# A change to a kernel

A Trainium2 kernel in Tile. Each change is traced through the code before it is run; then its result is given, and at the end why.

## The inputs

From the reference program:

~~~python
D_MODEL = 1024
BATCH = 1
SEQ = 512
DEPTH = 1
CHUNK = 64
N_META = 16
Q_BLOCK = 128
D_MIX = D_MODEL
FOX_HEADS = 8
FOX_HEAD_DIM = 64
FOX_WIDTH = FOX_HEADS * FOX_HEAD_DIM
HG_HEADS = 4
HG_EXPAND = 128
HG_HEAD_V = (D_MIX - FOX_WIDTH) // HG_HEADS
HG_K = HG_HEADS * HG_EXPAND
HG_V = HG_HEADS * HG_HEAD_V
D_FF = -(-8 * D_MODEL // (3 * 256)) * 256
EPS = 1e-6
MASK_VALUE = -1e30
LOG_F_MIN = -30.0
IN_SIZES = (FOX_WIDTH, FOX_WIDTH, FOX_WIDTH, FOX_HEADS, HG_K, HG_K, HG_V, HG_V)
IN_COLS = sum(IN_SIZES)
DEPTH_2 = 2
GRID_W = 64
CTX_LEN = 256
N_MIXERS = 2
HEAD_DIM = 64
DA_HEADS = D_MODEL // (2 * HEAD_DIM)
NA_HEADS = D_MODEL // HEAD_DIM
NA_WIN_ROWS = 8
NA_WIN_COLS = 16
D_FF_2 = ((8 * D_MODEL + 3 * 256 - 1) // (3 * 256)) * 256
ROPE_THETA = 10000.0
_drawn_inputs = setup_inputs
def setup_inputs(seed=0):
    out = dict(first_inputs(seed))
    for name, value in second_inputs(seed + 1).items():
        if name != "x":
            out[name + "_2"] = value
    return out
def setup_inputs(seed=0):
    import zlib
    import numpy as np
    out = dict(_drawn_inputs(seed))
    spreads = {}
    factors = {'norm_mix_w': 3.626,
     'hgrn_norm_w': 6.253,
     'norm_ffn_w': 4.3,
     'norm_final_w': 2.773,
     'norm_mix_2': 6.58,
     'norm_ffn_2': 3.185,
     'da_lambda_q1_2': 4.394,
     'da_lambda_k1_2': 8.0,
     'da_subln_2': 5.378,
     'na_rpb_2': 56.538,
     'norm_final_2': 8.144}
    for name, (base, spread) in spreads.items():
        noise = np.random.default_rng([zlib.crc32(name.encode()), seed]).standard_normal(out[name].shape)
        drawn = base * np.exp(spread * noise) if base else spread * noise
        out[name] = __import__('jax').numpy.asarray(drawn.astype(out[name].dtype))
    for name, factor in factors.items():
        out[name] = (out[name] * factor).astype(out[name].dtype)
    return out
~~~

## The kernel

This version passes the check below. Parts that the changes do not touch are left out, as marked.

~~~python
from contextlib import ExitStack
from itertools import chain
import numpy as np
import concourse.bass as bass
import concourse.tile as tile
from concourse import mybir
F32 = mybir.dt.float32
F32R = mybir.dt.float32r
BF16 = mybir.dt.bfloat16
U8 = mybir.dt.uint8
I32 = mybir.dt.int32
AF = mybir.ActivationFunctionType
ALU = mybir.AluOpType
AX = mybir.AxisListType
PSUM = bass.MemoryType.PSUM
DRAM = bass.MemoryType.DRAM
D = 1024
KT = D // 128
T = 512
NT = T // 128
CTX = 256
NM = 16
TM = NM + T
FF = 2816
FT = FF // 128
FH = FT // 2
EPS = 1e-6
FOX_H = 8
HG_H = 4
LEVELS = (64, 32, 16, 8, 4, 2)
FPARTS = (8, 7, 7)
LAM_INIT = 0.8 - 0.6 * float(np.exp(-0.3 * 0))
NAK = CTX + 5 * 128
def f32(ap):
    return ap.bitcast(F32)
class Pool:
    def __init__(self, es, tc, name, bufs, space=None, side=None, **tags):
        kw = {"reuse_waits": "tile"} if space != DRAM else {}
        if space is not None:
            kw["space"] = space
        if side is not None:
            kw["side"] = side
        self.others = {}
        self.p, self.bufs, self.tags = es.enter_context(tc.tile_pool(name=name, bufs=bufs, **kw)), bufs, tags
    def tile(self, shape, dt, tag=None, name=None):
        tag = tag or name
        if tag in self.others:
            return self.others[tag].tile(shape, dt, tag, name)
        return self.p.tile(shape, dt, tag=tag, name=name, bufs=self.tags.get(tag, self.bufs))
class Kern:
    def __init__(self, ctx, tc, a, o):
        self.ctx, self.tc, self.nc, self.a, self.o = ctx, tc, tc.nc, a, o
        self.dmaq = 0
        self.const = Pool(ctx, tc, "const", 1)
        self.dram = Pool(ctx, tc, "dram", 1, DRAM)
        self.xnp = Pool(ctx, tc, "xn", 16)
        self.wp = Pool(ctx, tc, "w", 2, wraw=3)
        self.ps = Pool(ctx, tc, "ps", 1, PSUM, acc=2)
        self.pss, self.wx, self.wturn, self.due, self.rest = None, None, 0, [], []
        ctx.callback(lambda: self.pss.close())
        self.tmp = Pool(ctx, tc, "tmp", 4)
        self.small = Pool(ctx, tc, "small", 4)
    def scores_psum(self, **tags):
        if self.pss is not None:
            self.pss.close()
        self.pss = ExitStack()
        p = Pool(self.pss, self.tc, "pss", 1, PSUM, **tags)
        self.ps.others = {t: p for t in tags}
    def load(self, pool, name, ap, dt=F32, shape=None, **kw):
        t = pool.tile(list(shape or ap.shape), dt, name=name, **kw)
        self.nc.sync.dma_start(t, ap)
        return t
    def mm(self, out, lhsT, rhs, start, stop):
        self.nc.tensor.matmul(out, lhsT, rhs, start=start, stop=stop)
    def split_w(self, src, kt, cols, view=None):
        nc = self.nc
        raw = self.wp.tile([128, kt, cols], F32, tag="wraw", name="wraw")
        nc.sync.dma_start(raw if view is None else view(raw), src)
        pool = self.wp
        if self.wx is not None:
            self.wturn ^= 1
            pool = self.wx if self.wturn else self.wp
        hi = pool.tile([128, kt, cols], F32R, tag="whi", name="whi")
        nc.scalar.copy(hi, raw)
        lo = pool.tile([128, kt, cols], F32R, tag="wlo", name="wlo")
        nc.vector.tensor_tensor(out=lo, in0=raw, in1=f32(hi), op=ALU.subtract)
        return [hi[:, k] for k in range(kt)], [lo[:, k] for k in range(kt)]
    def mm3(self, out, wh, wl, xh, xl, first=True, last=True):
        n = len(wh)
        for k in range(n):
            self.mm(out, wh[k], xh[k], first and k == 0, False)
            self.mm(out, wh[k], xl[k], False, False)
            self.mm(out, wl[k], xh[k], False, last and k == n - 1)
    def split(self, hi, lo, src, scale=None):
        self.nc.scalar.copy(hi, src)
        return self.nc.vector.tensor_tensor(out=lo, in0=src, in1=f32(hi), op=ALU.subtract)
    def rsqrt(self, y, x):
        nc = self.nc
        u, p = (self.small.tile(list(x.shape), F32, tag=t, name=t) for t in ("rsq", "rsp"))
# ... lines 100 to 109 left out
    def mm_sum(self, out, tiles):
        for i, t in enumerate(tiles):
            self.mm(out, t, self.ones[:, 0:1], i == 0, i == len(tiles) - 1)
    def rstd_rows(self, psp, sq, n, count):
        nt = n // 128
        w = 128
        ps = psp.tile([128, 512], F32, tag="o", name="ps_ss")
        for i in range(nt):
            self.mm_sum(ps[:w, i:i + 1], [t[:, w * i:w * i + w] for t in sq])
        return self.rstd_bc(psp, ps[:w, :nt], w, nt, count)
    def rstd_bc(self, psp, ss, w, nt, count):
        nc, n = self.nc, w * nt
        ms = self.small.tile([w, nt], F32, tag="ms", name="ms")
        r = self.small.tile([w, nt], F32, tag="rstd", name="rstd")
        nc.vector.tensor_scalar(out=ms, in0=ss, scalar1=1.0 / count, scalar2=EPS, op0=ALU.mult, op1=ALU.add)
        self.rsqrt(r, ms)
        pb = psp.tile([128, 512], F32, tag="t", name="ps_rb")
        for i in range(nt):
            self.mm(pb[:, w * i:w * i + w], r[:, i:i + 1].broadcast_to([w, 128]), self.ident[:w, :w], True, True)
        return pb[:, :n]
    def add_sq(self, s, n, c0, c1):
        nc = self.nc
        for q, w in enumerate(s["sq"]):
            if n == 0 and c0 == 0:
                s["acc", q] = self.gp.tile([128, s["n"]], F32, tag=f"acc{q}{s['n']}", name="acc")
            if n == KT - 1:
                t = s["sq7", q, c0] = self.gp.tile([128, c1 - c0], F32, tag=f"sq7{q}{c1 - c0}", name="sq7")
            else:
                t = s["acc", q][:, c0:c1] if n == 0 else self.gp.tile([128, c1 - c0], F32, tag="sq", name="sq")
            nc.scalar.activation(out=t, in_=s["h"][n][:, c0:c1], func=AF.Square, scale=D ** -0.5 if w is None else w[:, n:n + 1])
            if 0 < n < KT - 1:
                acc = s["acc", q][:, c0:c1]
                s["add"] = nc.gpsimd.tensor_tensor(out=acc, in0=acc, in1=t, op=ALU.add)
    def seg_sq(self, seg, q=0):
        s, c0, c1 = seg
        return [s["acc", q][:, c0:c1], s["sq7", q, c0]]
    def norm_apply(self, hi, lo, h, rb, w, shift=None):
        nc = self.nc
        n = h.shape[-1]
        t = self.tmp.tile([128, n], F32, tag="t", name="nt")
        nc.vector.tensor_tensor(out=t, in0=h, in1=rb, op=ALU.mult)
        if shift is None:
            nc.scalar.activation(out=hi, in_=t, func=AF.Copy, scale=w)
            nc.vector.scalar_tensor_tensor(out=lo, in0=t, scalar=w, in1=f32(hi), op0=ALU.mult, op1=ALU.subtract)
        else:
            nc.scalar.activation(out=hi, in_=t, func=AF.Identity, scale=w, bias=shift)
            nc.vector.tensor_scalar(out=t, in0=t, scalar1=w, scalar2=shift, op0=ALU.mult, op1=ALU.add)
            nc.vector.tensor_tensor(out=lo, in0=t, in1=f32(hi), op=ALU.subtract)
    def setup(self):
        nc, a, c = self.nc, self.a, self.const
        self.ident = self.load(c, "ident", a["ident"])
        self.cols = self.load(c, "cols", a["cols"])
        self.identb = c.tile([128, 128], BF16, name="identb")
        nc.vector.tensor_copy(self.identb, self.ident)
        self.ones = c.tile([128, 1], F32, name="ones")
        nc.vector.memset(self.ones, 1.0)
        es = ExitStack()
        p = Pool(es, self.tc, "lam", 1)
        lam4 = self.load(p, "lam4", a["lam"])
        lj = p.tile([128, 2, 64], F32, name="lj")
        ls = self.small.tile([128, 4], F32, name="ls")
        nc.vector.tensor_tensor(out=lj, in0=lam4[:, 0:2], in1=lam4[:, 2:4], op=ALU.mult)
        nc.vector.tensor_reduce(out=ls[:, 0:2], in_=lj, axis=AX.X, op=ALU.add)
        nc.scalar.activation(out=ls[:, 0:2], in_=ls[:, 0:2], func=AF.Exp)
        self.nlam = c.tile([128, 1], F32, name="nlam")
        nc.vector.tensor_tensor(out=self.nlam, in0=ls[:, 1:2], in1=ls[:, 0:1], op=ALU.subtract)
        nc.vector.tensor_scalar(out=self.nlam, in0=self.nlam, scalar1=-LAM_INIT, scalar2=None, op0=ALU.add)
        self.subw = c.tile([128, 1], F32, name="subw")
        nc.vector.tensor_scalar(out=self.subw, in0=self.cols[:, 77:78], scalar1=1.0 - LAM_INIT, scalar2=None, op0=ALU.mult)
        es.close()
        self.scores_psum(s=3, t=2)
    def xtile(self, name, n=TM):
        p = self.cxp if n == CTX else self.xnp
        return p.tile([128, n], F32R, tag="x", name=name)
    def proj_c(self, psp, src, xh, xl, spans, w=None):
        wh, wl = w or self.split_w(src, KT, 128)
        outs = []
        for c0, c1 in spans:
            ps = psp.tile([128, 512], F32, tag="acc", name="ps_proj")
            self.mm3(ps[:, :c1 - c0], wh, wl, [x[:, c0:c1] for x in xh], [x[:, c0:c1] for x in xl])
            outs.append((ps[:, :c1 - c0], c0, c1))
        return outs
    def proj_t(self, psp, src, w, xh, xl, tiles):
        wh, wl = [], []
        for s in src:
            h, l = self.split_w(s, KT // 2, w)
            wh += h
            wl += l
        for ti, (t0, tn) in enumerate(tiles):
            ps = psp.tile([128, 512], F32, tag="acc", name="ps_v")
# ... lines 200 to 204 left out
    def block1_mix(self):
        nc, a, tc = self.nc, self.a, self.tc
        col = lambda n, w: self.cols[:, n:n + w]
        wmix = col(0, 8)
        psp = self.ps
        xh, xl = [self.xtile(f"xh{k}") for k in range(KT)], [self.xtile(f"xl{k}") for k in range(KT)]
        es = ExitStack()
        xp = Pool(es, tc, "b1s", 1)
        xt, hT = xp.tile([88, 6, D], F32, name="xt"), xp.tile([128, KT, TM], F32, name="hT")
        ws = []
        for i, (c0, c1) in enumerate(((0, 264), (264, TM))):
            for j in range(3 * i, 3 * i + 3):
                nc.sync.dma_start(xt[:, j], a["xt"][:, j])
            for j in ((0,), (2,))[i]:
                ws.append(self.split_w(a["w_in_c"][j], KT, 128))
            for k in range(0, KT, 4):
                nc.sync.dma_start(hT[:, k:k + 4, c0:c1], a["xT"][:, k:k + 4, c0:c1])
            if i == 0:
                ws.append(self.split_w(a["w_in_c"][1], KT, 128))
        ss, rb = self.small.tile([88, 6], F32, tag="xss", name="xss"), []
        for i in range(2):
            for j in range(3 * i, 3 * i + 3):
                junk = xp.tile([88, D], F32, name=f"xj{j}")
# ... lines 228 to 230 left out
                else:
                    nc.scalar.activation(out=junk, in_=xt[:, j], func=AF.Square, accum_out=ss[:, j:j + 1])
            rb.append(self.rstd_bc(psp, ss[:, 3 * i:3 * i + 3], 88, 3, D))
        for i, c in enumerate((slice(0, 264), slice(264, TM))):
            for k in range(KT):
                self.norm_apply(xh[k][:, c], xl[k][:, c], hT[:, k, c], rb[i], wmix[:, k:k + 1])
        es.close()
        self.ada_setup()
        full, lat = ((0, 264), (264, 528)), ((NM, TM),)
        proj = lambda i, spans: self.proj_c(psp, a["w_in_c"][i], xh, xl, spans)
        tiles = [(NM + 128 * i, 128) for i in range(NT)] + [(0, NM)]
        self.mh, self.ml = [None] * KT, [None] * KT
        mes = ExitStack()
        mp = Pool(mes, tc, "mix", 1, side="right")
        self.of = [mp.tile([128, T], F32, name=f"of{k}") for k in range(KT)]
        vst = mp.tile([128, NT + 1, FOX_H, 2, 64], F32R, name="vst")
        ffl = mp.tile([128, NT + 1, 8], F32, name="ffl")
        es = ExitStack()
        bp = Pool(es, tc, "h1", 1, side="right")
        ring = Pool(es, tc, "h1r", 2, side="right")
        lbr = col(40, 4)
        lbm = self.small.tile([128, 4], F32, name="lbm")
        nc.vector.tensor_tensor(out=lbm, in0=lbr, in1=lbr, op=ALU.subtract)
        lbe = self.small.tile([128, 4], F32, name="lbe")
        nc.scalar.activation(out=lbe, in_=lbm, func=AF.Exp)
        lbi = self.small.tile([128, 4], F32, name="lbi")
        nc.vector.reciprocal(out=lbi, in_=lbe)
        lbs = self.small.tile([128, 4], F32, name="lbs")
        nc.vector.tensor_tensor(out=lbs, in0=lbe, in1=lbi, op=ALU.mult)
        lb = bp.tile([128, 4], F32, name="lb")
        nc.vector.tensor_tensor(out=lb, in0=lbs, in1=lbs, op=ALU.subtract)
        oml = bp.tile([128, 4], F32, name="oml")
        nc.vector.tensor_scalar(out=oml, in0=lb, scalar1=-1.0, scalar2=1.0, op0=ALU.mult, op1=ALU.add)
        scanm = self.load(bp, "scanm", a["scanm"])
        lmaskf = self.load(bp, "lmaskf", a["lmask"])
        lmask = bp.tile([128, 512], U8, name="lmask")
        nc.vector.tensor_copy(lmask, lmaskf)
        hk, hb = [], []
        hlf = [bp.tile([128, TM], F32, name=f"hlf{h}") for h in range(HG_H)]
        hk = [bp.tile([128, TM], F32, name=f"hk{h}") for h in range(HG_H)]
        for hs, i in (((0, 1), 0), ((2,), 0), ((0, 1), 1), ((2,), 1), ((3,), 0), ((3,), 1)):
            if hs[0] == len(ws):
                ws.append(self.split_w(a["w_in_c"][3], KT, 128))
            c0, c1 = full[i]
            pss = [psp.tile([128, 512], F32, tag="acc" if h < 2 else "s", name="ps_proj")[:, :c1 - c0] for h in hs]
            for k in range(KT):
                for h, ps in zip(hs, pss):
                    self.mm3(ps, ws[h][0][k:k + 1], ws[h][1][k:k + 1], [xh[k][:, c0:c1]], [xl[k][:, c0:c1]], k == 0, k == KT - 1)
            for h, ps in zip(hs, pss):
                nc.scalar.activation(out=hlf[h][:, c0:c1], in_=ps, func=AF.Sigmoid)
                nc.scalar.activation(out=hk[h][:, c0:c1], in_=ps, func=AF.Sigmoid, scale=-1.0)
        for h, (lf, k0) in enumerate(zip(hlf, hk)):
# ... lines 283 to 285 left out
        def silu(i, scale):
            q = bp.tile([128, T], F32, name=f"hqg{i}")
            for ps, c0, c1 in proj(i, lat):
                s = ring.tile([128, T], F32, tag="sg", name="sg")
                nc.scalar.activation(out=s, in_=ps, func=AF.Sigmoid)
                nc.vector.scalar_tensor_tensor(out=q, in0=s, scalar=scale, in1=ps, op0=ALU.mult, op1=ALU.mult)
            return q
        hq = [silu(HG_H + h, 128 ** -0.5) for h in range(HG_H)]
        for h in range(HG_H):
            lf = hlf[h]
            nc.scalar.activation(out=lf, in_=lf, func=AF.Ln)
            nc.vector.tensor_scalar(out=lf, in0=lf, scalar1=-30.0, scalar2=None, op0=ALU.max)
            b = bp.tile([128, TM], F32, name=f"hb{h}")
            nc.vector.tensor_tensor_scan(out=b, data0=scanm, data1=lf, initial=0.0, op0=ALU.mult, op1=ALU.add)
            hb.append(b)
        hv = bp.tile([128, NT + 1, 512], F32, name="hv")
        for c in range(2):
            for ti, tn, ps in self.proj_t(psp, a["w_in_t"][c], 256, xh, xl, tiles):
                nc.scalar.copy(hv[:tn, ti, 256 * c:256 * c + 256], ps[:tn, :256])
        env = dict(bp=bp, ring=ring, psp=psp, lmask=lmask)
        for h in range(HG_H):
            self.hgrn_head(h, env, hq[h], hk[h], hb[h], hlf[h], hv, lambda: silu(2 * HG_H + h, 1.0))
        nc.gpsimd.memset(ffl[:, NT], 0.0)
        bias_f = col(44, 8)
        for c in (1, 0):
            w = 256 + 8 * c
            for ti, tn, ps in self.proj_t(psp, a["w_in_f"] if c else a["w_in_t"][2], w, xh, xl, tiles):
# ... lines 313 to 316 left out
                if c:
                    nc.vector.tensor_tensor(out=ffl[:tn, ti], in0=ps[:tn, 256:264], in1=bias_f[:tn], op=ALU.add)
        es.close()
        es = ExitStack()
        bp = Pool(es, tc, "f1", 1, side="right")
        ring = Pool(es, tc, "f1r", 2, side="right", qs=4, ks=4)
        self.res1 = ExitStack()
        rp = Pool(self.res1, tc, "b1h", 1)
        self.h1 = [rp.tile([128, T], F32, name=f"h{k}") for k in range(KT)]
# ... lines 326 to 328 left out
        fe = bp.tile([128, NT + 1, 8], F32, name="fe")
# ... lines 330 to 333 left out
        lfT = bp.tile([8, TM], F32, name="lfT")
        ps = psp.tile([128, 512], F32, tag="acc", name="ps_lf")
# ... lines 336 to 338 left out
        ps = psp.tile([128, 512], F32, tag="acc", name="ps_lfm")
        nc.tensor.transpose(ps[:8, :NM], ffl[:NM, NT], self.ident[:NM, :NM])
        nc.scalar.copy(lfT[:, :NM], ps[:8, :NM])
        one8 = bp.tile([8, TM], F32, name="one8")
        nc.gpsimd.memset(one8, 1.0)
        cT = bp.tile([8, TM], F32, name="cT")
        nc.vector.tensor_tensor_scan(out=cT, data0=one8, data1=lfT, initial=0.0, op0=ALU.mult, op1=ALU.add)
        nc.vector.tensor_scalar(out=cT, in0=cT, scalar1=-8.0, scalar2=None, op0=ALU.mult)
        cD = self.dram.tile([8, TM], F32, name="cD")
        nc.sync.dma_start(cD, cT)
        causal = self.load(bp, "causal", a["causal"])
        causalb = bp.tile([128, 128], BF16, name="causalb")
        nc.vector.tensor_copy(causalb, causal)
# ... lines 352 to 361 left out
        self.res_a(psp, a["w_out_c"], 4, [(s1, 0, T)])
        es.close()
        mes.close()
    def fox_proj(self, p, env):
        nc, ring = self.nc, env["ring"]
        qt = ring.tile([128, 2, T], F32R, tag="qt", name="qt")
        kt = ring.tile([128, 2, TM], F32R, tag="kt", name="kt")
        for ps, c0, c1 in env["proj"](12 + 2 * p, env["full"]):
            self.split(kt[:, 0, c0:c1], kt[:, 1, c0:c1], ps)
        for ps, c0, c1 in env["proj"](13 + 2 * p, env["lat"]):
            self.split(qt[:, 0], qt[:, 1], ps)
        job = []
        for e, qk in enumerate(self.stack_qk(ring, qt, kt)):
            h = 2 * p + e
            cb = ring.tile([128, TM], F32, tag="cb", name="cb")
            nc.sync.dma_start(cb, env["cD"][h:h + 1].broadcast_to([128, TM]))
            job.append((h, qk, cb))
        return job
    def stack_qk(self, ring, qt, kt, low=False):
        dma, out = self.nc.sync.dma_start, []
        for e in range(2):
            q = ring.tile([128, qt.shape[2]], F32R, tag="qs", name="qs")
            k = ring.tile([128, kt.shape[2]], F32R, tag="ks", name="ks")
            own, d = slice(64 * e, 64 * e + 64), 0 if low else 64 * e
            for u, s in enumerate((slice(d, d + 64), slice(64 - d, 128 - d))):
                dma(f32(q[s]), f32(qt[own, u]))
                dma(f32(k[s]), f32(kt[own, 0]))
            if low and e:
                kl = ring.tile([64, kt.shape[2]], F32R, tag="kl", name="kl")
                dma(f32(kl), f32(kt[own, 1]))
            else:
                kl = kt[own, 1]
            out.append((q, k, q[d:d + 64], kl))
        return out
    def mm_scores(self, out, qk, q, k, last=True):
        self.mm(out, qk[0][:, q], qk[1][:, k], True, False)
        self.mm(out, qk[2][:, q], qk[3][:, k], False, last)
    def fox_pair(self, job, env):
        nc = self.nc
        ring, psp = env["ring"], env["psp"]
        for h, qk, cb in job:
            p, e = divmod(h, 2)
            oT = self.of[p]
            pts = ring.tile([128, NT * NM + 128 * 10], F32, tag="foxp", name="foxp")
            pt = []
            for i in range(NT):
                nk = NM + 128 * (i + 1)
                off = NM * i + 64 * i * (i + 1)
                pi = pts[:, off:off + nk]
                pt.append(pi)
                cuts = (0, nk) if nk <= 512 else (0, 264, nk)
                mx = self.small.tile([128, 2], F32, tag="fmx", name="fmx")
                for j, (c0, c1) in enumerate(zip(cuts, cuts[1:])):
                    ps = psp.tile([128, 512], F32, tag="s", name="ps_s")
# ... lines 416 to 421 left out
                st = self.small.tile([128, 3], F32, tag="fst", name="fst")
# ... lines 423 to 428 left out
            po = psp.tile([128, 512], F32, tag="o", name="ps_o")
            for j in [NT] + list(range(NT)):
                r, c0, i0 = (NM, 0, 0) if j == NT else (128, NM + 128 * j, j)
                tp = psp.tile([128, 512], F32, tag="t", name="ps_t")
                for i in range(i0, NT):
                    nc.tensor.transpose(tp[:r, 128 * i:128 * i + 128], pt[i][:, c0:c0 + r], self.ident)
                ph = ring.tile([128, T], F32R, tag="ph", name="ph")
                pl = ring.tile([128, T], F32R, tag="pl", name="pl")
# ... lines 437 to 444 left out
    def out_split(self, k):
        self.mh[k], self.ml[k] = self.xtile(f"mh{k}", T), self.xtile(f"ml{k}", T)
        v = lambda t: t.rearrange("p (c r) -> p c r", r=8)
        self.split(v(self.mh[k]), v(self.ml[k]), self.of[k].rearrange("p (r c) -> p c r", r=8))
    def hgrn_head(self, h, env, q, k, b, lf, hv, gate):
        nc = self.nc
        ring, psp, bp = env["ring"], env["psp"], env["bp"]
        vs = slice(128 * h, 128 * h + 128)
        blk = lambda t: t[:, NM:].rearrange("p (n t) -> p n t", t=128)
        bB, qB, kB = blk(b), q.rearrange("p (n t) -> p n t", t=128), blk(k)
        at = ring.tile([128, NT, 128], F32, tag="at", name="at")
        nc.gpsimd.memset(at, 0.0)
        off = 0
        for m in LEVELS:
            ns = 64 // m
            b4, q4, k4 = (t.rearrange("p n (s u m) -> p (n s) u m", u=2, m=m) for t in (bB, qB, kB))
            e = ring.tile([128, NT * ns, 2, m], F32, tag="lv_e", name="lv_e")
# ... lines 462 to 465 left out
            qe = ring.tile([128, NT * ns, m], F32, tag="lv_q", name="lv_q")
            nc.vector.tensor_tensor(out=qe, in0=q4[:, :, 1], in1=e[:, :, 1], op=ALU.mult)
            ke = ring.tile([128, NT * ns, 2, m], F32, tag="lv_k", name="lv_k")
            nc.vector.tensor_tensor(out=ke, in0=k4, in1=e, op=ALU.mult)
            ps = psp.tile([128, 512], F32, tag="s", name="ps_a")
# ... lines 471 to 474 left out
            a4 = at.rearrange("p n (s u m) -> p n s u m", u=2, m=m)
            msk = env["lmask"][:, off:off + 64].rearrange("p (s m) -> p s m", m=m)
            off += 64
            for n in range(NT):
                nc.vector.copy_predicated(out=a4[:, n, :, 1], mask=msk, data=ps[:, 64 * n:64 * n + 64].rearrange("p (s m) -> p s m", m=m))
        e = ring.tile([128, NT, 64, 2], F32, tag="lv_e", name="lv_e2")
# ... lines 481 to 483 left out
        qe = ring.tile([128, NT, 64, 2], F32, tag="lv_q", name="lv_q2")
        ke = ring.tile([128, NT, 64, 2], F32, tag="lv_k", name="lv_k2")
# ... lines 486 to 490 left out
        ps = psp.tile([128, 512], F32, tag="s", name="ps_a2")
        for n in range(NT):
            fl = lambda t: t[:, n].rearrange("p s u -> p (s u)")
            self.mm(ps[:, 128 * n:128 * n + 128], fl(ke), fl(qe), True, True)
        nc.vector.copy_predicated(out=at, mask=env["lmask"][:, off:off + 128][:, None, :].broadcast_to([128, NT, 128]),
                                  data=ps.rearrange("p (n t) -> p n t", t=128))
        kd = ring.tile([128, TM], F32, tag="kd", name="kd")
# ... lines 498 to 502 left out
        qd = ring.tile([128, T], F32, tag="qd", name="qd")
        nc.scalar.activation(out=qd, in_=b[:, NM:], func=AF.Exp)
        dec = self.small.tile([128, NT], F32, tag="dec", name="dec")
        nc.vector.tensor_copy(dec, qd.rearrange("p (n t) -> p n t", t=128)[:, :, 127])
        nc.vector.tensor_tensor(out=qd, in0=qd, in1=q, op=ALU.mult)
        tp = psp.tile([128, 512], F32, tag="t", name="ps_kt")
# ... lines 509 to 511 left out
        ktk = ring.tile([128, 512], F32, tag="ktk", name="ktk")
        nc.scalar.copy(ktk[:, :384], tp[:, :384])
        nc.scalar.copy(ktk[:NM, 384:], tp[:NM, 384:])
        su = psp.tile([128, 512], F32, tag="t", name="ps_su")
# ... lines 516 to 518 left out
        st = ring.tile([128, NT, 128], F32, tag="st", name="st")
# ... lines 520 to 523 left out
        po = psp.tile([128, 512], F32, tag="o", name="ps_ho")
# ... lines 525 to 530 left out
        sq = self.tmp.tile([128, T], F32, tag="t", name="hsq")
        nc.scalar.activation(out=sq, in_=oh, func=AF.Square)
        rb = self.rstd_rows(psp, [sq], T, 128)
        hg = gate()
        nc.vector.tensor_tensor(out=oh, in0=oh, in1=rb, op=ALU.mult)
        nc.vector.scalar_tensor_tensor(out=oh, in0=oh, scalar=self.cols[:, 52:53], in1=hg, op0=ALU.mult, op1=ALU.mult)
    def res_a(self, psp, src, k0, segs):
        ks = [(k0 + k) % KT for k in range(6)]
        cuts = ((k0, KT), (0, k0 - 2)) if k0 else ((0, 6),)
        for n in range(KT):
            w = [self.split_w(src[n, :, c0:c1], c1 - c0, 128) for c0, c1 in cuts]
            wh, wl = ([t for x in w for t in x[u]] for u in range(2))
            for s, c0, c1 in segs:
                ps = psp.tile([128, 512], F32, tag="acc", name="ps_res")[:, :c1 - c0]
                self.mm3(ps, wh, wl, [s["oh"][k][:, c0:c1] for k in ks], [s["ol"][k][:, c0:c1] for k in ks])
                self.add_res(s, n, ps, c0, c1)
    def res_b(self, psp, src, k0, segs, after):
        ks = [(k0 + 6) % KT, (k0 + 7) % KT]
        w = [self.split_w(src[4 * i:4 * i + 4, :, ks[0]:ks[0] + 2].rearrange("n p k c -> p n k c"), KT, 128,
                          lambda t: t.rearrange("p (n k) c -> p n k c", k=2)) for i in range(2)]
        for s, c0, c1 in segs:
            for n in range(KT):
                wh, wl = (x[2 * (n % 4):2 * (n % 4) + 2] for x in w[n // 4])
                ps = psp.tile([128, 512], F32, tag="acc", name="ps_res")[:, :c1 - c0]
                self.mm3(ps, wh, wl, [s["oh"][k][:, c0:c1] for k in ks], [s["ol"][k][:, c0:c1] for k in ks])
                self.add_res(s, n, ps, c0, c1)
                self.add_sq(s, n, c0, c1)
            after((s, c0, c1))
    def add_res(self, s, n, ps, c0, c1):
        nc, h = self.nc, s["h"][n][:, c0:c1]
        if s["gate"] is None:
            nc.vector.tensor_tensor(out=h, in0=h, in1=ps, op=ALU.add)
        else:
            nc.vector.scalar_tensor_tensor(out=h, in0=ps, scalar=s["gate"][:, n:n + 1], in1=h, op0=ALU.mult, op1=ALU.add)
    def ffn(self, psp, parts, pool, wgu, wdn, segs, first, held, last, after, side=iter(())):
        nc = self.nc
        f0 = 0
        for part, kt in enumerate(parts):
            hp = pool(part)
            fh, fl = {}, {}
            for j in range(kt):
                wg = self.split_w(wgu[f0 + j, 0], KT, 128)
                wu = self.split_w(wgu[f0 + j, 1], KT, 128)
                for s, c0, c1 in (segs if part + j else first):
                    x = lambda q: [t[:, c0:c1] for t in s[q]]
                    pg = psp.tile([128, 512], F32, tag="acc", name="ps_g")[:, :c1 - c0]
                    self.mm3(pg, *wg, x("xh"), x("xl"))
                    pu = psp.tile([128, 512], F32, tag="s", name="ps_u")[:, :c1 - c0]
                    self.mm3(pu, *wu, x("xh"), x("xl"))
                    n, i = s["n"], (s["n"], j)
                    if i not in fh:
                        fh[i] = hp.tile([128, n], F32R, tag=f"fh{n}", name="fh")
                        fl[i] = hp.tile([128, n], F32R, tag=f"fl{n}", name="fl")
                    g = self.gp.tile([128, n], F32, tag=f"g{n}", name="g")[:, :c1 - c0]
# ... lines 585 to 592 left out
            for ns, over in [((n,), segs) for n in range(n0)] + [(tuple(range(n0, KT)), last)] * end:
                w = [self.split_w(wdn[part][n], kt, 128) for n in ns]
                for s, c0, c1 in over:
                    for n, (wh, wl) in zip(ns, w):
                        ps = psp.tile([128, 512], F32, tag="acc", name="ps_d")[:, :c1 - c0]
# ... lines 598 to 604 left out
    def norm_x(self, psp, seg, w, shift, late=False):
        s, c0, c1 = seg
        rb = self.rstd_rows(psp, self.seg_sq(seg), c1 - c0, 1)
        if self.due:
            self.norm_tiles(*self.due.pop(0))
        self.due.append((seg, rb, w, shift, range(6 if late else KT)))
        if late:
            self.rest.append((seg, rb, w, shift, range(6, KT)))
    def norm_tiles(self, seg, rb, w, shift, ks):
        s, c0, c1 = seg
        nh, nl = s.setdefault("nh", []), s.setdefault("nl", [])
        for k in ks:
            if len(nh) == k:
                nh.append(self.xtile(f"nh{k}", s["n"]))
                nl.append(self.xtile(f"nl{k}", s["n"]))
            self.norm_apply(nh[k][:, c0:c1], nl[k][:, c0:c1], s["h"][k][:, c0:c1], rb, w[:, k:k + 1],
                            None if shift is None else shift[:, k:k + 1])
    def norm_done(self, *streams):
        for x in self.due + self.rest:
            self.norm_tiles(*x)
        self.due, self.rest = [], []
        for s in streams:
            s["xh"], s["xl"] = s.pop("nh"), s.pop("nl")
    def block1_ffn(self):
        nc, a, tc = self.nc, self.a, self.tc
        self.cxp = Pool(self.ctx, tc, "cxn", 16, side="right")
        es = ExitStack()
        psp = self.ps
# ... lines 633 to 640 left out
        wes = ExitStack()
        def pool(part):
            if part == 2:
                for _ in side:
                    pass
                aes.close()
                self.wx = Pool(wes, tc, "wx", 2, side="right")
            return hp
        self.h2d = self.dram.tile([KT, 128, T], F32, name="h2d")
        wfd = self.const.tile([128, 8], F32, name="wfd")
# ... lines 651 to 663 left out
    def block_seam(self, psp, seg):
        nc = self.nc
        s, c0, c1 = seg
        n, nt = c1 - c0, (c1 - c0) // 128
        wf = self.cols[:, 16:24]
        if not self.due:
            self.wseam = self.const.tile([128, 8], F32, name="wseam")
            nc.vector.tensor_tensor(out=self.wseam, in0=wf, in1=self.amod(0, 0, 1, 24), op=ALU.mult)
        ps = psp.tile([128, 512], F32, tag="o", name="ps_ss")
# ... lines 673 to 675 left out
        ms = self.small.tile([128, 2, nt], F32, tag="seam_ms", name="seam_ms")
        r = self.small.tile([128, 2, nt], F32, tag="seam_r", name="seam_r")
# ... lines 678 to 680 left out
        pb = psp.tile([128, 2, n], F32, tag="t", name="ps_rb")
# ... lines 682 to 687 left out
        rows = self.gp.tile([128, n], F32, tag="rows", name="rows")
        nc.scalar.copy(rows, pb[:, 0])
        def res():
            for k in range(KT):
                t = self.gp.tile([128, n], F32, tag="h2", name="h2")
                nc.gpsimd.tensor_tensor(out=t, in0=s["h"][k][:, c0:c1], in1=rows, op=ALU.mult)
                nc.gpsimd.tensor_scalar(out=t, in0=t, scalar1=wf[:, k:k + 1], scalar2=None, op0=ALU.mult)
                nc.gpsimd.dma_start(self.h2d[k, :, c0:c1], t)
        self.seam.append(res)
    def mod(self, layer, cond, which):
        return self.mods[layer, cond][:, 8 * which:8 * which + 8]
    def amod(self, layer, cond, which, wcol):
        nc = self.nc
        t = self.const.tile([128, 8], F32, name=f"am{layer}{cond}{which}")
        nc.vector.scalar_tensor_tensor(out=t, in0=self.mod(layer, cond, which), scalar=1.0, in1=self.cols[:, wcol:wcol + 8], op0=ALU.add, op1=ALU.mult)
        return t
    def ada_setup(self):
        nc, a, c = self.nc, self.a, self.const
        self.ada_b = self.load(c, "ada_b", a["ada_b"])
        self.mods = {(l, i): c.tile([128, 48], F32, name=f"mod{l}{i}") for l in range(2) for i in range(2)}
    def ada_job(self, es, layer, side):
# ... lines 709 to 711 left out
        for i in range(2):
            t = pool.tile([128, D], F32, name=f"cond{i}")
# ... lines 714 to 716 left out
        for t in range(48):
            w = pool.tile([128, D], F32, tag="adaw", name="adaw")
            nc.sync.dma_start(w, a["ada_w"][layer, t])
            for cond in range(2):
                if cond and layer and t >= 16:
                    continue
                junk = pool.tile([128, D], BF16, tag="junk", name="junk")
# ... lines 724 to 732 left out
    def ctx_norm(self, es):
        nc = self.nc
        p = Pool(es, self.tc, "l0c", 1, side="right")
        s = self.ctx0 = dict(n=CTX, sq=(None,))
        s["h"] = [p.tile([128, CTX], F32, name=f"c{k}") for k in range(KT)]
        for k in range(KT):
            nc.sync.dma_start(s["h"][k], self.a["ctxT"][:, k])
        for k in range(KT):
            self.add_sq(s, k, 0, CTX)
        self.norm_x(self.ps, (s, 0, CTX), self.amod(0, 1, 1, 24), self.mod(0, 1, 0))
        self.norm_done(s)
        yield
    def layer0(self):
        nc, a, tc = self.nc, self.a, self.tc
        lat, ctx = dict(n=T, xh=self.x0[0], xl=self.x0[1], sq=(None,)), self.ctx0
        es = ExitStack()
        psp = self.ps
# ... lines 750 to 752 left out
        ring = Pool(es, tc, "l0r", 1, qs=2, ks=2, v=3, pm=2, of=3)
# ... lines 754 to 756 left out
        od = self.dram.tile([6, 128, CTX + T], F32, name="od")
        def out_split(h, o):
            for st, c0 in ((ctx, 0), (lat, CTX)):
                n = st["n"]
                st["oh"][h], st["ol"][h] = self.xtile(f"oh{h}", n), self.xtile(f"ol{h}", n)
                if o is None:
                    t = self.tmp.tile([128, n], F32, tag="t", name="od")
                    nc.gpsimd.dma_start(t, od[h, :, c0:c0 + n])
                else:
                    t = o[:, c0:c0 + n]
                self.split(st["oh"][h], st["ol"][h], t)
# ... lines 768 to 777 left out
        lat["h"] = [hl.tile([128, T], F32, name=f"hl{k}") for k in range(KT)]
        ctx["h"] = [hl.tile([128, CTX], F32, name=f"hc{k}") for k in range(KT)]
# ... lines 780 to 791 left out
        def after(seg, layer, w, which, late):
            cond = seg[0] is ctx
            self.norm_x(psp, seg, w[1 - cond], self.mod(layer, cond, which), late)
# ... lines 795 to 797 left out
        es = ExitStack()
# ... lines 799 to 805 left out
        w2 = []
        def pool(part):
            if part == 2:
                for _ in side:
                    pass
                w2.extend(self.amod(1, st is ctx, 1, 32) for st, _, _ in segs)
            return hp
# ... lines 813 to 816 left out
        self.h3d = self.dram.tile([KT, 128, T], F32, name="h3d")
# ... lines 818 to 823 left out
    def da_proj(self, h, env):
        nc, a = self.nc, self.a
        psp, ring, early, lat, ctx = (env[x] for x in ("psp", "ring", "early", "lat", "ctx"))
# ... lines 827 to 829 left out
        for u in range(2):
            wh, wl = self.split_w(a["da_qk"][h, u], KT, 128)
            pt = (mine if u else early).tile([128, 2, CTX + T], F32R, tag="kt" if u else "qt", name="qk")
            pc = psp.tile([128, 512], F32, tag="acc", name="ps_qc")[:, :CTX]
            self.mm3(pc, wh, wl, ctx["xh"], ctx["xl"])
            self.split(pt[:, 0, :CTX], pt[:, 1, :CTX], pc)
            pl = psp.tile([128, 512], F32, tag="acc", name="ps_ql")
            self.mm3(pl, wh, wl, lat["xh"], lat["xl"])
            xs = early.tile([128, T], F32, tag="rw", name="rw")
            for d in range(0, 128, 32):
                nc.scalar.copy(xs[d:d + 32], pl[d ^ 32:(d ^ 32) + 32])
            ta = self.tmp.tile([128, T], F32, tag="t", name="ta")
# ... lines 842 to 847 left out
        if h % 2 == 0:
# ... lines 849 to 853 left out
            self.da_vs = vs = [ring.tile([128, 6, 2, 128], F32R, tag="v", name="v") for _ in range(2)]
            for ti in range(0, 6, 2):
                ps = psp.tile([128, 2, 256], F32, tag="acc", name="ps_v")
# ... lines 857 to 866 left out
    def da_head(self, hd, env):
        nc = self.nc
        psp, ring = env["psp"], env["ring"]
        qk, v = hd
        o = ring.tile([128, CTX + T], F32, tag="of", name="of")
        sm = self.small.tile([128, 2, 6], F32, tag="dsum", name="dsum")
        for q0 in range(0, CTX + T, 256):
            nkt = 2 if q0 == 0 else 6
            nk = 128 * nkt
            pth = ring.tile([128, 6, 256], F32R, tag="pth", name="pth")
            ptl = ring.tile([128, 6, 256], F32R, tag="ptl", name="ptl")
            for i0, ni in ((0, 2),) if q0 == 0 else ((0, 1), (1, 1)):
                qt = q0 // 128 + i0
                sc = psp.tile([128, 3 * 512], F32, tag="s3", name="ps_sc")
                pm = ring.tile([128, 2 * (CTX + T)], F32, tag="pm", name="pm")
# ... lines 882 to 888 left out
                mx = self.small.tile([128, 4], F32, tag="dmx", name="dmx")[:, :len(maps)]
# ... lines 890 to 895 left out
                w = self.small.tile([128, 2], F32, tag="dw", name="dw")[:, :ni]
                nc.vector.reciprocal(out=w, in_=sm[:, 1, qt:qt + ni])
                nc.vector.scalar_tensor_tensor(out=w, in0=w, scalar=self.nlam, in1=sm[:, 0, qt:qt + ni], op0=ALU.mult, op1=ALU.mult)
                tp = psp.tile([128, 6, 128], F32, tag="t2", name="ps_t")
# ... lines 900 to 907 left out
            po = psp.tile([128, 512], F32, tag="o", name="ps_o")[:, :256]
# ... lines 909 to 914 left out
    def da_norm(self, o, s, env):
        nc, psp = self.nc, env["psp"]
        sq = env["ring"].tile([128, CTX + T], F32, tag="osq", name="osq")
        nc.scalar.activation(out=sq, in_=o, func=AF.Square)
        ps = psp.tile([128, 512], F32, tag="o", name="ps_ss")
        for i in range(6):
            self.mm(ps[:, i:i + 1], sq[:, 128 * i:128 * i + 128], self.ones[:, 0:1], True, True)
        ms = self.small.tile([128, 6], F32, tag="dms", name="dms")
        r = self.small.tile([128, 6], F32, tag="drstd", name="drstd")
# ... lines 924 to 926 left out
        pb = psp.tile([128, 6, 128], F32, tag="t2", name="ps_rb")
# ... lines 928 to 930 left out
    def layer1(self):
        nc, a, tc = self.nc, self.a, self.tc
        lat, ctx = self.lat, self.cx
        es = ExitStack()
        psp = self.ps
        od = self.dram.tile([6, 128, T], F32, name="od1")
        ees = ExitStack()
        early = Pool(ees, tc, "l1e", 1, qs=2, ks=2)
        ring = Pool(es, tc, "l1r", 1, side="right", qs=2, ks=2, v=3, bias=2, pt=3, of=3)
# ... lines 940 to 942 left out
        for u, x in enumerate(("xh", "xl")):
            for k in range(KT):
                t = early.tile([128, 128], F32R, name=f"e{x}{k}")
# ... lines 946 to 948 left out
        def out_split(p, o):
            if o is None:
                o = self.tmp.tile([128, T], F32, tag="t", name="od")
                nc.gpsimd.dma_start(o, od[p])
            lat["oh"][p], lat["ol"][p] = self.xtile(f"oh{p}", T), self.xtile(f"ol{p}", T)
            self.split(lat["oh"][p], lat["ol"][p], o)
# ... lines 955 to 963 left out
        lat["h"] = [hl.tile([128, T], F32, name=f"hm{k}") for k in range(KT)]
# ... lines 965 to 983 left out
    def final(self, seg):
        nc = self.nc
        s, c0, c1 = seg
        rb = self.rstd_rows(self.ps, self.seg_sq(seg), c1 - c0, 1)
        for k in range(KT):
            t = self.tmp.tile([128, c1 - c0], F32, tag="t", name="fin")
            nc.vector.scalar_tensor_tensor(out=t, in0=s["h"][k][:, c0:c1], scalar=self.cols[:, 69 + k:70 + k], in1=rb, op0=ALU.mult, op1=ALU.mult)
            nc.sync.dma_start(self.o[k, :, c0:c1], t)
    def na_proj(self, p, env):
        nc, a = self.nc, self.a
        psp, ring, lat, ctx = env["psp"], env["ring"], env["lat"], env["ctx"]
        mine = ring if p % 2 else env["early"]
        qt = mine.tile([128, 2, T], F32R, tag="qt", name="qt")
        wh, wl = self.split_w(a["na_qk"][p, 0], KT, 128)
        ps = psp.tile([128, 512], F32, tag="acc", name="ps_q")
# ... lines 999 to 1001 left out
        kt = mine.tile([128, 2, NAK], F32R, tag="kt", name="kt")
        wh, wl = self.split_w(a["na_qk"][p, 1], KT, 128)
        ps = psp.tile([128, 512], F32, tag="acc", name="ps_k")
# ... lines 1005 to 1010 left out
        pc = psp.tile([128, 512], F32, tag="acc", name="ps_kc")[:, :CTX]
# ... lines 1012 to 1014 left out
        if p % 2 == 0:
# ... lines 1016 to 1020 left out
            vs = [ring.tile([128, 6, 2, 2, 64], F32R, tag="v", name="v") for _ in range(2)]
            self.na_vs = vs
            for ti in range(6):
                st = ctx if ti < 2 else lat
                if ti % 2 == 0:
                    ps = psp.tile([128, 2, 256], F32, tag="acc", name="ps_v")
# ... lines 1027 to 1044 left out
    def na_pair(self, job, env):
        nc, a = self.nc, self.a
        psp, ring, lat = env["psp"], env["ring"], env["lat"]
        p, qk, v = job
        oT = ring.tile([128, T], F32, tag="of", name="of")
        for e in range(2):
            h = 2 * p + e
            bias = ring.tile([128, 5, 256], F32, tag="bias", name="bias")
            nc.gpsimd.memset(bias[:, 0], 0.0)
            nc.sync.dma_start(bias[:, 1:5], a["na_bias"][h])
            pth = ring.tile([128, NT, 4, 128], F32R, tag="pth", name="pth")
            ptl = ring.tile([128, NT, 4, 128], F32R, tag="ptl", name="ptl")
            for i in range(NT):
                ps = psp.tile([128, 512], F32, tag="s", name="ps_s")
                pt = ring.tile([128, 512], F32, tag="pt", name="pt")
# ... lines 1060 to 1063 left out
                st = self.small.tile([128, 3], F32, tag="nst", name="nst")
# ... lines 1065 to 1071 left out
                tp = psp.tile([128, 4, 128], F32, tag="t", name="ps_t")
# ... lines 1073 to 1075 left out
            po = psp.tile([128, NT, 128], F32, tag="o", name="ps_o")
# ... lines 1077 to 1091 left out
def cmaj(w, n=128):
    k, c = w.shape
    return np.ascontiguousarray(w.reshape(k // 128, 128, c // n, n).transpose(2, 1, 0, 3))
def colv(v):
    return np.ascontiguousarray(np.asarray(v).reshape(-1, 128).T)
def tmaj(x):
    return np.ascontiguousarray(x.T.reshape(KT, 128, -1).transpose(1, 0, 2))
def layout(x, meta, norm_mix_w, w_in, fox_f_bias, hgrn_lb_raw, hgrn_norm_w, w_out, norm_ffn_w,
# ... lines 1100 to 1103 left out
    A = {}
# ... lines 1105 to 1113 left out
    fq, fk, fv, ff, hq, hf, hi, hg = np.split(w, np.cumsum([512, 512, 512, 8, 512, 512, 512]), axis=1)
    cols = [hf, hq, hg]
# ... lines 1116 to 1135 left out
    def gu(g, u):
        return np.ascontiguousarray(np.stack([cmaj(g), cmaj(u)], 1))
    def dn(w):
        out, f0 = [], 0
        for kt in FPARTS:
            out.append(cmaj(w[128 * f0:128 * (f0 + kt)]))
            f0 += kt
        return out
# ... lines 1144 to 1168 left out
    A["rope"] = np.ascontiguousarray(np.stack([np.tile(np.cos(ang), (4, 1)), np.tile(np.repeat([-1, 1], 32), 2)[:, None] * np.tile(np.sin(ang), (4, 1))], 1).astype(np.float32))
# ... lines 1170 to 1187 left out
def kernel(**inputs):
# ... lines 1189 to 1192 left out
    a = {n: nc.dram_tensor(n, v.shape, mybir.dt.from_np(v.dtype), kind="ExternalInput").ap() for n, v in arrays.items()}
    out = nc.dram_tensor("out", (KT, 128, T), F32, kind="ExternalOutput").ap()
# ... lines 1195 to 1206 left out
~~~

## The check

Each version is built for the chip and then run in the instruction-level simulator with its race detector on. The run must end, and the outputs must be finite and agree with the reference within bounds. A version can fail by a data race, a semaphore race, a deadlock, NaN or inf, wrong values, a read of memory that it has not written, or a refusal by the build. The simulator fills memory that was never written with NaN and refuses most reads of bytes that still belong to an earlier tile. Tile gives a tile its slot at its first write; tiles of one tag take their slots in the order in which the code first writes them, while other ready work may be reordered; a deadlock over slots is found when the kernel is built.

## Change 1, to the kernel above

~~~diff
--- before.py
+++ after.py
@@ -163,10 +163,8 @@
         nc.vector.tensor_copy(self.identb, self.ident)
         self.ones = c.tile([128, 1], F32, name="ones")
         nc.vector.memset(self.ones, 1.0)
-        es = ExitStack()
-        p = Pool(es, self.tc, "lam", 1)
-        lam4 = self.load(p, "lam4", a["lam"])
-        lj = p.tile([128, 2, 64], F32, name="lj")
+        lam4 = self.load(self.tmp, "lam4", a["lam"], tag="t")
+        lj = self.tmp.tile([128, 2, 64], F32, tag="t", name="lj")
         ls = self.small.tile([128, 4], F32, name="ls")
         nc.vector.tensor_tensor(out=lj, in0=lam4[:, 0:2], in1=lam4[:, 2:4], op=ALU.mult)
         nc.vector.tensor_reduce(out=ls[:, 0:2], in_=lj, axis=AX.X, op=ALU.add)
@@ -176,7 +174,6 @@
         nc.vector.tensor_scalar(out=self.nlam, in0=self.nlam, scalar1=-LAM_INIT, scalar2=None, op0=ALU.add)
         self.subw = c.tile([128, 1], F32, name="subw")
         nc.vector.tensor_scalar(out=self.subw, in0=self.cols[:, 77:78], scalar1=1.0 - LAM_INIT, scalar2=None, op0=ALU.mult)
-        es.close()
         self.scores_psum(s=3, t=2)
     def xtile(self, name, n=TM):
         p = self.cxp if n == CTX else self.xnp
@@ -268,11 +265,11 @@
         hk, hb = [], []
         hlf = [bp.tile([128, TM], F32, name=f"hlf{h}") for h in range(HG_H)]
         hk = [bp.tile([128, TM], F32, name=f"hk{h}") for h in range(HG_H)]
-        for hs, i in (((0, 1), 0), ((2,), 0), ((0, 1), 1), ((2,), 1), ((3,), 0), ((3,), 1)):
+        for hs, i, tag in (((0, 1), 0, "acc"), ((2,), 0, "s"), ((0, 1), 1, "s"), ((2,), 1, "acc"), ((3,), 0, "acc"), ((3,), 1, "s")):
             if hs[0] == len(ws):
                 ws.append(self.split_w(a["w_in_c"][3], KT, 128))
             c0, c1 = full[i]
-            pss = [psp.tile([128, 512], F32, tag="acc" if h < 2 else "s", name="ps_proj")[:, :c1 - c0] for h in hs]
+            pss = [psp.tile([128, 512], F32, tag=tag, name="ps_proj")[:, :c1 - c0] for h in hs]
             for k in range(KT):
                 for h, ps in zip(hs, pss):
                     self.mm3(ps, ws[h][0][k:k + 1], ws[h][1][k:k + 1], [xh[k][:, c0:c1]], [xl[k][:, c0:c1]], k == 0, k == KT - 1)
~~~

### Trace

1. Hunks in order.
   - `setup`, first hunk: `lam4` and `lj` leave the one-buffer pool "lam" for `self.tmp`, tag "t", 4 slots.
   - `setup`, second hunk: `es.close()` of that pool goes; the `ExitStack` went with the first hunk.
   - `block1_mix`, third hunk: each pass of the first projection loop carries its own PSUM tag. The tags by pass become acc, s, s, acc, acc, s. Before, heads 0 and 1 took "acc" and heads 2 and 3 took "s".

2. `lam4`/`lj`: are the call and sizes legal? `load(self, pool, name, ap, dt=F32, shape=None, **kw)` forwards `tag="t"` to `Pool.tile`, which accepts it. `lj` is 2*64*4 = 512 bytes per partition, and `lam4`, sliced `0:2` and `2:4` against it, is about 1024 bytes. The largest other "t" tiles are `[128, T]` F32, 2048 bytes, and a slot takes the largest. No growth follows.

3. Who writes these bytes before they are read? The DMA in `load` writes `lam4`, the `tensor_tensor` writes `lj`, and `tensor_reduce` reads it. Two of 4 slots are taken, and both come free after those two vector instructions, which depend only on the DMA. Later "t" tiles wait on the tile releases that Tile generates. Nothing else used the "lam" pool, so its close guarded nothing further. This part holds.

4. PSUM count for the loop. `Pool(ctx, tc, "ps", 1, PSUM, acc=2)` with "o" gives 3 banks and `scores_psum(s=3, t=2)` gives 5, making 8. Passes by number:
   - P1 ((0,1),0): acc, acc.
   - P2 ((2,),0): s.
   - P3 ((0,1),1): s, s.
   - P4 ((2,),1): acc.
   - P5 ((3,),0): acc.
   - P6 ((3,),1): s.
   P2 and P3 together hold exactly 3 "s" slots, so bank count alone blocks nothing. Each tile has its own bank and starts with `k == 0`, so no accumulation group clears another's bits.

5. Are the weights resident for the order the loop now imposes? The three earlier `split_w` calls run for w_in_c 0, then 1 (`if i == 0`), then 2, so `ws[0..2]` match heads 0..2. `self.wp = Pool(ctx, tc, "w", 2, wraw=3)` gives "whi" and "wlo" 2 slots each. `self.wx` is None here, so `pool = self.wp`. Slot 0 holds `ws[0]`, slot 1 holds `ws[1]`, and the third "whi" must wait for one of them to be released.

6. When are `ws[0]` and `ws[1]` released? Their last readers are the P3 matmuls, `ws[h][0][k:k + 1]` for h = 0, 1 at i = 1, up to k = 7. So the hi tile of `ws[2]` gets a slot only after P3 has read `ws[0]` to the end.

7. How did the previous tags get past this, with P2 written before P3? There P2 wrote "s" while P3 wrote "acc". P3's acc tiles needed only P1's two sigmoid readers per tile to finish. P3 is ready work on a different tag, so it may go ahead of P2. Then `ws[0]` frees, `ws[2]` is written, and P2 runs. The old tags permitted exactly this reordering.

8. Does the new tagging permit it? P2's tile and P3's two tiles are all "s", in the one pool that `self.ps.others` points to. Tiles of one tag are first written in code order, so P3's k = 0 matmul for head 0 cannot be the first write of its tile until P2's k = 0 matmul has written P2's tile. That P2 matmul reads `ws[2][0][0:1]`, a slice of the hi tile waiting in step 5.

9. The cycle:
   - P3's first write waits for P2's first write.
   - P2's first write waits for `whi` of `ws[2]`.
   - That waits for release of `ws[0]` or `ws[1]`.
   - That release waits for P3.
   The free third "s" bank does not help, since the block is the order of first writes. A third "whi" slot would break it, but `wraw=3` widens only the raw tag. "wlo" has the same shortage.

10. Could anything before the loop free a "whi" slot? `rstd_bc`, `norm_apply` and `ada_setup` do not touch `ws`. P1 is not the last reader. P4 to P6 come after P2 and P3, and `ws[3]` queues behind `ws[2]` on "whi". No exit appears. Left-out lines 228-230 sit in the statistics loop; the P1–P6 loop is printed whole.

11. Weighing: the `tmp` move is sound, and bank count and accumulation flags are sound. The slot cycle of step 9 is independent of timing and holds on every schedule, so it should be met while the kernel is built. The forecast is a deadlock over slots.

Verdict before the run: it deadlocks (chance of passing: 4 in 100).

### Result

The version deadlocked.

~~~text
DeadlockException: Deadlock detected!
Tile whi_141 (needed by I-142, InstTensorCopy from kernel.py::84) is waiting for a slot of tag 'whi' (without tag= or offset=, a tile's tag is its name) of pool 'w' (bufs=2); all of that tag's slots are held by whi_124, whi_132.
Tile wraw_582 (needed by I-583, InstDMACopy from kernel.py::78) is waiting for a slot of tag 'wraw' (without tag= or offset=, a tile's tag is its name) of pool 'w' (bufs=3); all of that tag's slots are held by wraw_139, wraw_474, wraw_547.
Tile at_1427 (needed by I-1428, InstMemset from kernel.py::453) is waiting for a slot of tag 'at' (without tag= or offset=, a tile's tag is its name) of pool 'h1r' (bufs=2); all of that tag's slots are held by at_1207, at_987.
If the tiles on a line above must be live at the same time, raise bufs= for their tag or give some of them another tag.
  line 1192, in kernel: with tile.TileContext(nc) as tc:
~~~

## Trying a fix

Step 9 found this cycle: `whi_141` is the hi tile of `ws[2]`, and its holders `whi_124` and `whi_132` belong to `ws[0]` and `ws[1]`. The `wraw` and `at` lines are likely its consequences. Pass P3 has to be written ahead of P2 on "s".

~~~diff
--- before.py
+++ after.py
@@ -266,5 +266,5 @@
         hlf = [bp.tile([128, TM], F32, name=f"hlf{h}") for h in range(HG_H)]
         hk = [bp.tile([128, TM], F32, name=f"hk{h}") for h in range(HG_H)]
-        for hs, i, tag in (((0, 1), 0, "acc"), ((2,), 0, "s"), ((0, 1), 1, "s"), ((2,), 1, "acc"), ((3,), 0, "acc"), ((3,), 1, "s")):
+        for hs, i, tag in (((0, 1), 0, "acc"), ((0, 1), 1, "s"), ((2,), 0, "s"), ((2,), 1, "acc"), ((3,), 0, "acc"), ((3,), 1, "s")):
             if hs[0] == len(ws):
                 ws.append(self.split_w(a["w_in_c"][3], KT, 128))
~~~

Heads 0 and 1 now finish both spans before any "s" or "acc" tile that needs `ws[2]`, so both "whi" slots come free for `ws[2]` and then `ws[3]`; "wlo" follows alike. Every pass keeps its changed tag, and the three "s" tiles still fit. The `len(ws)` test still loads head 3 at its first pass. The remaining risk is a second slot fault that this one hid, which looks small. Chance of passing: 93 in 100.

The patched version passed the check.

The run confirms that the swapped pass order removes the deadlock and that no second slot fault lay behind it; the patched version was not run on a chip. The patch cures the fault. It gives up only the written place of `((2,), 0, "s")`: with two "whi" slots, P2 has to wait for reads of P3 in any case. Writing P3 first is not the only mend, although the try says that it "has to be": with a tag for P2 that P3 does not use, the two passes would again be unordered by tag. That variant was not run. The `tmp` move passed along with the retagging, so neither is proven alone.

## Why change 1 failed

The rule that decides the case is the check's statement that tiles of one tag are first written in code order; the two slots come from `Pool(ctx, tc, "w", 2, wraw=3)`. Before the change, "s" for head 2 and "acc" for heads 0 and 1 left the two passes unordered by tag, so the pass that frees the weights could go first.

On a chip. The build stops while the instructions are being ordered, so no program exists and nothing reaches a chip.

The trace in hindsight. Steps 6 to 9 decided it, and they hold.

The counts hold: 3 + 5 = 8 banks, 2 "whi" slots, 3 "s" tiles in P2 and P3. The patched version keeps all three counts and passes, which shows that the order of the passes was at fault and not the number of "s" banks.

Step 10 names left-out lines 228-230 but rests nothing on them. The `tmp` move that step 11 calls sound is in the patched version, which passed.

To carry over. When a change gives tiles of two passes one shared tag, check that the earlier pass in code order does not need a slot which only the later pass releases; count the slots of the operand tiles as well as of the retagged ones.
